# A change to a kernel

A Trainium2 kernel in raw Bass. Each change is traced through the code before it is run; then its result is given, and at the end why.

## The inputs

From the reference program:

~~~python
D_MODEL = 1024
BATCH = 1
SEQ = 256
DEPTH = 1
DEC_BATCH = 8
DEC_SEQ = 1
PAST_LEN = 256
PAGE_SIZE = 128
H_A = 4
DK_A = 128
DV_A = 128
W_A = H_A * DV_A
HGRN_CHUNK = 64
H_B = 4
DK_B = 64
DV_B = 2 * DK_B
QK_B = H_B * 2 * DK_B
W_B = H_B * DV_B
Q_BLOCK = 128
NEG_INF = -1e30
N_EXPERTS = 32
TOP_K = 4
D_FF = D_MODEL
SWIGLU_LIMIT = 7.0
SWIGLU_ALPHA = 1.702
MOE_BLOCK = 128
EPS = 1e-6
IN_SPLITS = (W_A, 2 * W_A, 3 * W_A, 4 * W_A, 4 * W_A + QK_B, 4 * W_A + 2 * QK_B,
             4 * W_A + 2 * QK_B + W_B, 4 * W_A + 2 * QK_B + W_B + D_MODEL)
D_IN = 4 * W_A + 2 * QK_B + W_B + 2 * D_MODEL
kernel_name = 'hgrn2_diffattn_moe_decoder_step'
~~~

The reference program's inputs, by name, type and shape:

~~~text
x_prompt: float32 [1, 256, 1024]
x_sample: float32 [8, 1, 1024]
cache_k: float32 [1, 20, 128, 4, 128]
cache_v: float32 [1, 20, 128, 4, 128]
state_hgrn: float32 [1, 8, 4, 128, 128]
page_table: int32 [8, 2]
c_prompt: float32 [1, 1024]
c_sample: float32 [8, 1024]
w_mod: float32 [1, 1024, 6144]
b_mod: float32 [1, 6144]
g_pre_mix: float32 [1, 1024]
g_post_mix: float32 [1, 1024]
g_pre_ffn: float32 [1, 1024]
g_post_ffn: float32 [1, 1024]
w_in: float32 [1, 1024, 5632]
hgrn_lb: float32 [2, 512]
g_hgrn: float32 [1, 4, 128]
lam_q1: float32 [1, 64]
lam_k1: float32 [1, 64]
lam_q2: float32 [1, 64]
lam_k2: float32 [1, 64]
g_subln: float32 [1, 128]
w_proj_a: float32 [1, 512, 1024]
w_proj_b: float32 [1, 512, 1024]
w_out: float32 [1, 1024, 1024]
w_router: float32 [1, 1024, 32]
b_router: float32 [1, 32]
w_gate_up: float32 [1, 32, 1024, 2048]
b_gate_up: float32 [1, 32, 2048]
w_down: float32 [1, 32, 1024, 1024]
b_down: float32 [1, 32, 1024]
~~~

## The kernel

This version passes the check below. Parts that the changes do not touch are left out, as marked.

~~~python
import math
from contextlib import ExitStack
import numpy as np
import concourse.bass as bass
from concourse import mybir
F32 = mybir.dt.float32
BF16 = mybir.dt.bfloat16
I32 = mybir.dt.int32
U32 = mybir.dt.uint32
ALU = mybir.AluOpType
ACT = mybir.ActivationFunctionType
AX = mybir.AxisListType.X
P = 128
D = 1024
KC = D // P
TP = 256
NS = 8
T = TP + NS
NCH = 3
# ... lines 20 to 22 left out
CHUNK = 64
NHC = TP // CHUNK
# ... lines 25 to 27 left out
E = 32
TOPK = 4
M = 32
MAXB = E + T * TOPK // M + 1
# ... lines 32 to 43 left out
CONST_WIDTHS = [("ident", 128), ("ones", 128), ("tri", 128), ("iota_slot", M), ("iota_e", E), ("onehot_e", E),
                ("steps", 9), ("slot", 1), ("causal", 128), ("bias", H * 384), ("scan", T),
                ("sbias", PAST + 1), ("pair", 32), ("selt", NS), ("maps", 2), ("lamc", 2)]
CONST = {}
_at = 0
for _n, _w in CONST_WIDTHS:
    CONST[_n] = (_at, _w)
    _at += _w
NCONST = _at
def constants():
    c = np.zeros((P, NCONST), np.float32)
    def put(name, a):
        at, w = CONST[name]
        c[: a.shape[0], at:at + w] = a
    p = np.arange(P)
    put("ident", np.eye(P))
# ... lines 60 to 71 left out
    put("scan", np.tile((np.arange(T) % CHUNK != 0) & (np.arange(T) < TP), (P, 1)))
# ... lines 73 to 80 left out
    put("onehot_e", (p[:, None] % E == np.arange(E)[None, :]).astype(np.float32))
# ... lines 82 to 106 left out
AUX = {n: i for i, n in enumerate(AUX_ORDER)}
# ... lines 108 to 110 left out
def build(nc, a, o):
    ctx = ExitStack()
    with ctx:
# ... lines 114 to 116 left out
        def S(name):
            if name not in sems:
                sems[name] = ctx.enter_context(nc.semaphore(name))
            return sems[name]
# ... lines 121 to 124 left out
        at = 12 * SLOT
# ... lines 126 to 140 left out
        cst = sb("cst", [P, NCONST])
# ... lines 142 to 164 left out
        PB = [ctx.enter_context(nc.psum_tensor(f"PB{i}", [P, 512], F32)) for i in range(8)]
        def C(name, rows=P):
            at, w = CONST[name]
            return cst[0:rows, at:at + w]
        ident = C("ident")
        def late_tile(i, n=H * T):
            return late[:, i * H * T:i * H * T + n]
        AQ, FG, LN, GC, KK, KD, ET, OA, OB = (
# ... lines 173 to 178 left out
        at = base + 4096 + H * T
# ... lines 180 to 210 left out
        bias_t = gates[0:E, 3 * D:4 * D]
        wr = sb("wr", [P, KC, E])
        wrA = C("scan")[:, 0:KC * E].rearrange("p (k e) -> p k e", k=KC)
        br = sb("br", [P, E])
        VC, VG1, VG2, VLB, VGA, VGB, NV = 0, 72, 80, 88, 96, 100, 101
        at += H * T
        assert at + 612 <= 8 * SLOT
        ssm = late[:, at:at + 612]
        sS = ssm[:, 0:128].rearrange("p (g r) -> p g r", g=NPG)
        sP = ssm[0:64, 128:128 + PAST + 1]
        sC = ssm[0:64, 388:420]
        sD = ssm[:, 420:516]
        self_prod = ssm[:, 516:548].rearrange("p (b h) -> p b h", b=NS)
        self_lhs = ssm[:, 548:612]
        self_lhs4 = self_lhs.rearrange("p (b h m) -> p b h m", b=NS, h=H)
        sPb = att_even[0:64, 0, 0:P]
        sm = {}
        at = 0
        for n, w in (("ssq", 3), ("rs", 3), ("lb", 12), ("omlb", 4), ("lam", 8), ("egl", 16), ("nm", 16),
                     ("l", 16), ("r", 16), ("snm", 1), ("sl", 1), ("sr", 1), ("top", 24), ("idx", 24),
                     ("idf", 24), ("ge", 12), ("gs", 3), ("gr", 3), ("g", 12), ("grel", 12),
                     ("nb", 32), ("incl", 32), ("cmp", 32), ("first", NCH), ("y2", 6), ("vaT", 32), ("vbT", 32),
                     ("osa", 32), ("osb", 32), ("gsl", 1), ("coef", 1), ("s2", 6), ("rs2", 3), ("lcon", 2 * E)):
            sm[n] = (at, w)
            at += w
        assert at <= 672, at
        def sv(n, lo=0, hi=None, rows=P, r0=0):
            s, w = sm[n]
            return small[r0:rows, s + lo:s + (w if hi is None else hi)]
        mo = {}
        modf = mod[:, :, :].rearrange("p g n -> p (g n)")
        attf = att_even[:, :, :].rearrange("p m n -> p (m n)")
        dead, _w = CONST["bias"]
# ... lines 244 to 249 stand in the diff
        b_down = [modf[:, 0:512], gpost[:, :]]
        gate_T = wr[:, :, :].rearrange("p k e -> p (k e)")[:, 0:NCH * E]
        mo["xT"] = cst[:, dead:dead + 256]
        mo["actT"] = cst[:, dead + 256:dead + 512]
        onehot = cst[:, dead + 512:dead + 896].rearrange("p (c k e) -> p c k e", c=NCH, k=TOPK)
        mask = cst[:, dead + 896:dead + 992].rearrange("p (c e) -> p c e", c=NCH)
        lg = cst[:, dead + 992:dead + 1088].rearrange("p (c e) -> p c e", c=NCH)
        picked = cst[:, dead + 1088:dead + 1472].rearrange("p (c k e) -> p c k e", c=NCH, k=TOPK)
        place = mo["Pm"].rearrange("p (c e) -> p c e", c=NCH)
        ytile = cst[:, dead:dead + D]
        mo["eqG"] = cst[:, dead + 1088:dead + 1472]
        mo["Pg"] = cst[:, dead + 512:dead + 608]
        square = modf[:, 0:D]
        ysq = modf[:, 0:512]
        ffn_scale = [(0, D, gates[:, 0:D])]
        ffn_shift = [(0, 512, tok[:, :]), (512, D, gpost[:, :])]
        ffn_scale_s = [(0, 768, attf[0:NS, :]), (768, D, C("sbias", NS)[:, 0:256])]
        ffn_shift_s = [(0, 512, modf[0:NS, 1024:1536]), (512, D, gpre[0:NS, :])]
        x1r = big[:, 3 * UNIT:3 * UNIT + NCH * D].rearrange("p (c d) -> p c d", c=NCH)
        g2r = big[:, 4 * UNIT:4 * UNIT + 2 * D].rearrange("p (s d) -> p s d", s=2)
        outr = big[:, 5 * UNIT:5 * UNIT + NCH * D].rearrange("p (c d) -> p c d", c=NCH)
        acc_of = {(0, 0): PB[0], (0, 1): PB[1], (1, 0): PB[2], (1, 1): PB[3]}
        GU = PB[4]
        DN, MISC, ACC2 = (PB[5 + ((AUX["pos"] + 1) + i) % 3] for i in range(3))
        def acc(c, half):
            return acc_of[c, half][:, :]
        def unit_slot(n):
            if n % NSLOT == NSLOT - 1:
                return hTG[:, 0:UNIT]
            return big[:, (n % NSLOT) * UNIT:(n % NSLOT + 1) * UNIT]
        def unit_landed(n):
            return S(f"w{n % NSLOT}_landed"), 16 * (n // NSLOT + 1)
        def slot(i):
# ... lines 283 to 300 left out
        def _(sp):
# ... lines 302 to 310 left out
            for dst, src in ((vrows[VC:VC + 8, :], a["c_prompt"].rearrange("a (k p) -> (a k) p", p=P)),
                             (vrows[VC + 8:VC + 72, :], a["c_sample"].rearrange("a (k p) -> (a k) p", p=P)),
                             (ident, a["consts"][:, 0:P])):
# ... lines 314 to 372 left out
            for j in range(4):
                cols = slice(j * 256, (j + 1) * 256)
# ... lines 375 to 382 left out
        def _(pool):
# ... lines 384 to 469 left out
            pool.tensor_copy(sel[:, :], C("onehot_e", 96)).then_inc(S("sel_ready"), 1)
# ... lines 471 to 475 left out
            for j in range(4):
                for half in range(2):
                    pool.dma_start(b_down[half][32 * j:32 * j + 32, :], a["b_down"][0, :, half * 512:(half + 1) * 512]
# ... lines 479 to 483 left out
        def _(pe):
# ... lines 485 to 494 left out
            def tr(out, in_, n=P):
                return pe.transpose(out, in_, ident[0:n, 0:n])
# ... lines 497 to 510 left out
            def mods_after(u, half):
                for _ in range(MODS_AFTER[2 * IN_ORDER.index(u) + half]):
# ... lines 513 to 539 left out
            def in_tok(u, *between):
                names = IN_NAMES[u]
                banks = [proj_bank(n) for n in names]
                for half in range(2):
                    w = unit("in", u, half)
                    for c in range(2):
                        for k in range(KC):
                            mm = pe.matmul(banks[c][:, half * 256:(half + 1) * 256], hT[:, k, c * P:(c + 1) * P],
                                           w[:, k * 256:(k + 1) * 256], start=(k == 0), stop=(k == KC - 1))
                        if half:
                            mm.then_inc(S("proj_full"), 1)
                        for step in between[3 * half + c]:
                            step[0](*step[1:])
                    for k in range(KC):
                        j = k % 4
                        mm = pe.matmul(banks[2][32 * j:32 * j + 32, half * 256:(half + 1) * 256], hT[:, k, T - 32:T],
                                       w[:, k * 256:(k + 1) * 256], start=(k < 4), stop=(k >= 4))
                    mm.then_inc(S("proj_full" if half else "tok_half"), 1)
                    mods_after(u, half)
                    for step in between[3 * half + 2]:
# ... lines 560 to 610 left out
            def value_rows(name):
# ... lines 612 to 614 left out
                full(pe.matmul(bank[0:NS, :], C("selt"), tok[:, :], start=True, stop=True))
            def value_cols(name):
                bank = begin(name)
                for h in range(H):
                    mm = pe.matmul(bank[:, h * NS:(h + 1) * NS], tok[:, h * P:(h + 1) * P], C("selt"),
# ... lines 620 to 656 left out
            def sample_scores():
# ... lines 658 to 663 left out
                full(pe.matmul(bank[0:64, PAST:PAST + 1], self_lhs, C("ones")[:, 0:1], start=True, stop=True))
# ... lines 665 to 680 left out
            def sample_outputs():
                bank = begin("sv")
                pe.wait_ge(S("vals_ready"), 1)
                for h in range(H):
                    mm = pe.matmul(bank[:, h * NS:(h + 1) * NS], vals[:, h * P:(h + 1) * P],
                                   C("onehot_e")[:, h:E:H], start=True, stop=True)
                full(mm)
            def state_outputs():
                bank = begin("so")
                pe.wait_ge(S("vals_ready"), 2)
                for h in range(H):
                    mm = pe.matmul(bank[:, h * NS:(h + 1) * NS], vals[:, h * P:(h + 1) * P],
                                   C("onehot_e")[:, 0:NS], start=True, stop=True)
                full(mm)
            def head_sums(branch, sq):
                for i in range(3):
                    bank = begin(f"n{branch}{i}")
                    pe.wait_ge(S(f"sq{branch}_ready"), 1)
                    full(pe.matmul(bank[:, 0:352], C("ones"), sq[:, i * 352:(i + 1) * 352], start=True, stop=True))
# ... lines 700 to 717 left out
            in_tok(6, [(rows_from, "qs", QT, slice(TP, T), NS)],
                   [(rows_from, "tok0", KT_, slice(0, P), P)],
                   [(rows_from, "tok1", KT_, slice(P, 2 * P), P)],
                   [(rows_from, "toks", KT_, slice(TP, T), NS)],
# ... lines 722 to 730 left out
            in_T(8, [(chunk_update, 0), (value_rows, "vas"), (sample_values, 1)],
                 [(chunk_update, 1), (rows_from, "kks", KK, slice(TP, T), NS)],
# ... lines 733 to 794 left out
            out_rows(0, 0).then_inc(S("yo_full"), 1)
            pe.wait_ge(S("yt_ready"), 2)
            for i in range(2):
                full(pe.matmul(begin(f"ys{i}")[0:NS, :], C("selt"), ytile[:, i * 512:(i + 1) * 512],
                               start=True, stop=True))
            out_rows(0, 1).then_inc(S("yo_full"), 1)
            x1_T(2, 0, "xs")
            out_rows(1, 0).then_inc(S("yo_full"), 1)
            x1_T(0, 2, "xa0", "xa1")
            logits(2)
            out_rows(1, 1).then_inc(S("yo_full"), 1)
            logits(0)
            x1_T(1, 4, "xb0", "xb1")
            logits(1)
            bank = begin("pos")
            for c, blocks in ((2, (2,)), (0, (2, 0)), (1, (2, 0, 1))):
                for b in blocks:
                    pe.wait_ge(S("mask_ready"), CHUNKS.index(b) + 1)
                    mm = pe.matmul(bank[:, c * E:(c + 1) * E], C("tri") if b == c else C("ones"), mask[:, b, :],
                                   start=(b == blocks[0]), stop=(b == blocks[-1]))
            full(mm)
            for b in CHUNKS:
                mm = pe.matmul(GU[:, 0:E], C("ones"), mask[:, b, :], start=(b == 2), stop=(b == 1))
            mm.then_inc(S("totals_full"), 1)
            def zero(bank, n):
                pe.matmul(bank[:, 0:n], zeros[:, :], biases[:, 0:n], start=True, stop=False)
            def down_biases():
                pe.wait_ge(S("bdown_loaded"), 16 * 8)
                pe.wait_ge(S("gate_T_ready"), 1)
                for c in range(2):
                    for half in range(2):
                        for j in range(4):
                            rows = slice(32 * j, 32 * j + 32)
                            pe.matmul(acc(c, half)[rows, :], gate_T[rows, c * E:(c + 1) * E], b_down[half][rows, :],
                                      start=False, stop=False, tile_position=(32 * j, 32 * j))
                for j in range(4):
                    pe.matmul(ACC2[32 * j:32 * j + 32, 0:256], gate_T[0:32, 2 * E:3 * E],
                              b_down[j // 2][0:32, (j % 2) * 256:(j % 2 + 1) * 256],
                              start=False, stop=False, tile_position=(0, 32 * j))
            def groups(row):
                return row.rearrange("p (t u h j c) -> p t j h u c", t=2, u=2, h=2, j=2)
            def gather():
                for c in range(NCH):
                    for j in range(4):
                        by_row = xn[:, c, :].rearrange("t (u g i r) -> t g u r i", u=4, g=4, r=2)[:, j]
                        mm = pe.matmul(MISC[32 * j:32 * j + 32, 0:256], mo["Pm"][:, c * M:(c + 1) * M],
                                       by_row, start=(c == 0), stop=(c == NCH - 1))
                mm.then_inc(S("gathered"), 1)
# ... lines 843 to 858 stand in the diff
                    n = rows_of[c]
                    for j in range(4):
                        mm = pe.matmul(GU[32 * j:32 * j + 32, c * P:c * P + n], mo["Pg"][0:n, c * M:(c + 1) * M],
                                       ident[0:n, 0:n], start=True, stop=True, tile_position=(0, 32 * j))
                mm.then_inc(S("gates_turned"), 1)
            pe.wait_ge(S("zeros_ready"), 1)
            pe.wait_ge(S("sel_ready"), 1)
            for c in range(2):
                for half in range(2):
                    zero(acc(c, half), 512)
            pe.wait_ge(S("P_ready"), 1)
            pe.wait_ge(S("h2_ready"), NCH + 2)
            gather()
            pe.wait_ge(S("aux_free"), AUX["rt1"] + 1)
            zero(ACC2, 256)
            pe.wait_ge(S("tab_ready"), 1)
            for e in range(E):
                if e == 2:
                    down_biases()
                first = pe.value_load(tab[0:1, e:e + 1], min_val=0, max_val=MAXB)
                last = pe.value_load(tab[0:1, e + 1:e + 2], min_val=1, max_val=MAXB)
                with pe.Fori(first, last) as b:
                    pe.wait_ge(S("xT_ready"), b + 1)
                    pe.wait_ge(S("pgT_ready"), b + 1)
                    for j in range(4):
                        pe.matmul(GU[32 * j:32 * j + 32, :], sel[:, e:e + 1].to_broadcast([96, M]), groups(biases[:, :])[:, j // 2, j % 2],
                                  start=True, stop=False)
                    for u in range(4):
                        pe.wait_ge(*unit_landed(e * NU + u))
                        w = unit_slot(e * NU + u)
                        for r in range(2):
                            for j in range(4):
                                mm = pe.matmul(GU[32 * j:32 * j + 32, :], mo["xT"][:, (2 * u + r) * M:(2 * u + r + 1) * M],
                                               groups(w[:, r * 2 * D:(r + 1) * 2 * D])[:, j // 2, j % 2],
                                               start=False, stop=(u == 3 and r == 1))
                        mm.then_inc(S("w_used"), 1)
                    pe.wait_ge(S("P_ready"), b + 2)
                    pe.wait_ge(S("y_ready"), b + 1)
                    gather()
                    scatter_prompt(False)
                    scatter_samples(False)
                    pe.wait_ge(S("pg_ready"), b + 1)
                    pe.wait_ge(S("gu_free"), b + 1)
                    pe.wait_ge(S("sig_ready"), b + 1)
                    gates_T()
                    pe.wait_ge(S("actT_ready"), b + 1)
                    for u in range(2):
                        pe.wait_ge(*unit_landed(e * NU + 4 + u))
                        w = unit_slot(e * NU + 4 + u)
                        for r in range(4):
                            for half in range(2):
                                j = 2 * half + r % 2
                                mm = pe.matmul(DN[32 * j:32 * j + 32, :], mo["actT"][:, (4 * u + r) * M:(4 * u + r + 1) * M],
                                               w[:, r * D + half * 512:r * D + (half + 1) * 512],
                                               start=(u == 0 and r < 2), stop=(u == 1 and r >= 2))
                        mm.then_inc(S("w_used"), 1)
# ... lines 915 to 923 stand in the diff
            mm.then_inc(S("samples_summed"), 1)
        @block.scalar
        def _(act):
            chain = {}
            def do(ins, sem="act_link"):
                chain[sem] = chain.get(sem, 0) + 1
                ins.then_inc(S(sem), 1)
                act.wait_ge(S(sem), chain[sem])
            for dst, src in ((vrows[VG1:VG1 + 8, :], a["g_pre_mix"].rearrange("a (k p) -> (a k) p", p=P)),
                             (vrows[VG2:VG2 + 8, :], a["g_pre_ffn"].rearrange("a (k p) -> (a k) p", p=P)),
                             (vrows[VLB:VLB + 8, :], a["hgrn_lb"].rearrange("a (k p) -> (a k) p", p=P)),
                             (vrows[VGA:VGA + 4, :], a["g_hgrn"][0]),
                             (vrows[VGB:VGB + 1, :], a["g_subln"])):
                act.dma_start(dst, src).then_inc(S("small_loaded"), 16)
            act.dma_start(x[0:NS, 2, :], a["x_sample"][:, 0, :]).then_inc(S("x_loaded"), 16)
            act.wait_ge(S("vt_ready"), 1)
            do(act.activation(VTs[:, 0:72], VT[:, 0:72], ACT.Sigmoid), "csig_ready")
            act.wait_ge(S("x_loaded"), 32)
            act.wait_ge(S("ssq_zero"), 1)
            for c in range(NCH):
                n = rows_of[c]
                do(act.activation(hTf[0:n, 0:D], x[0:n, c, :], ACT.Square,
                                  accum_out=sv("ssq", c, c + 1, n)))
            do(act.activation(sv("rs"), sv("ssq"), ACT.Sqrt, scale=1.0 / D, bias=eps[:, :]), "rms_ready")
            act.wait_ge(S("vt_ready"), 2)
            do(act.activation(sv("lb", 4, 12), sv("lb", 4, 12), ACT.Exp), "lbe_ready")
            for k in range(KC):
                act.wait_ge(S("aux_full"), AUX[f"xt{k}"] + 1)
                act.wait_ge(S("aux_free"), AUX[f"xt{k}"])
                do(act.activation(hT[:, k, :], aux(f"xt{k}")[:, 0:T], ACT.Copy))
                act.nop().then_inc(S("aux_free"), 1)
            def bank(name):
                i = PROJ[name]
                act.wait_ge(S("proj_full"), i + 1)
                return PB[i % 4]
            def take(dst, name, j, func=ACT.Copy, **kw):
# ... lines 960 to 967 left out
            def take_rows(name, dst):
                for c in range(2):
                    do(act.activation(dst[:, c, :], bank(f"{name}{c}")[:, :], ACT.Copy), "proj_free")
                if name == "va":
                    act.wait_ge(S("aux_full"), AUX["vbT"] + 1)
                do(act.activation(tok[:, :], bank(f"{name}s")[:, :], ACT.Copy), "proj_free")
            for j in range(H):
                take(QT, "bq", j, scale=0.125)
                if j == 0:
                    act.dma_start(cst[:, P:], a["consts"][:, P:]).then_inc(S("cst_loaded"), 16)
# ... lines 978 to 1017 left out
            do(act.activation(sP, sP, ACT.Exp, bias=sv("snm", rows=64), accum_out=sv("sl", rows=64)), "sp_ready")
# ... lines 1019 to 1034 left out
            for i in range(3):
# ... lines 1036 to 1038 left out
                act.nop().then_inc(S("aux_free"), 1)
# ... lines 1040 to 1050 left out
            def x1T_copy(c, i, name):
                act.wait_ge(S("aux_full"), AUX[name] + 1)
                do(act.activation(hT[:, 4 * i:4 * i + 4, c * P:(c + 1) * P],
                                  aux(name)[:, :].rearrange("p (k t) -> p k t", k=4), ACT.Copy), f"x1T{c}_copied")
                act.nop().then_inc(S("aux_free"), 1)
            act.wait_ge(S("rows_stored"), 144)
            for step, c in enumerate(CHUNKS):
                n = rows_of[c]
                y_square(c, 0)
                if c == 1:
                    act.wait_ge(S("aux_free"), AUX["xa0"])
                    for i in range(2):
                        x1T_copy(0, i, f"xa{i}")
                y_square(c, 1)
                act.wait_ge(S("squares_summed"), 2 * step + 1)
                do(act.activation(sv("rs", c, c + 1, n), sv("rs", c, c + 1, n), ACT.Sqrt, scale=1.0 / D,
                                  bias=eps[0:n, :]), "roots_ready")
                for i in range(2):
                    act.wait_ge(S("x1_half"), 2 * step + i + 1)
                    cols = slice(i * 512, (i + 1) * 512)
                    do(act.activation(square[0:n, cols], x[0:n, c, cols], ACT.Square,
                                      accum_out=sv("s2", 2 * c + i, 2 * c + i + 1, n)), "squares_ready")
                act.wait_ge(S("squares_summed"), 2 * step + 2)
                do(act.activation(sv("rs2", c, c + 1, n), sv("rs2", c, c + 1, n), ACT.Sqrt, scale=1.0 / D,
                                  bias=eps[0:n, :]), "roots_ready")
                if c == 1:
                    act.wait_ge(S("aux_free"), AUX["xb1"])
                    x1T_copy(1, 1, "xb1")
            for step, c in enumerate(CHUNKS):
                n = rows_of[c]
                act.wait_ge(S("top_ready"), step + 1)
                do(act.activation(sv("ge", 4 * c, 4 * c + 4, n), sv("top", 8 * c, 8 * c + 4, n), ACT.Exp,
                                  bias=sv("gr", c, c + 1, n), accum_out=sv("gs", c, c + 1, n)), "ge_ready")
            act.wait_ge(S("tab_ready"), 1)
            nblocks = act.value_load(tab[0:1, E:E + 1], min_val=1, max_val=MAXB)
            with act.Fori(0, nblocks) as b:
                act.wait_ge(S("w_used"), b * NU + 4)
                act.activation(mo["sig"], GU[0:64, :], ACT.Sigmoid, scale=ALPHA).then_inc(S("sig_ready"), 1)
# ... lines 1089 to 1095 stand in the diff
            act.wait_ge(S("scattered"), nblocks + 2)
            for c in range(2):
                for half in range(2):
                    do(act.activation(outr[:, c, half * 512:(half + 1) * 512], acc(c, half), ACT.Square,
                                      accum_out=sv("y2", 2 * c + half, 2 * c + half + 1)), "m2_ready")
                act.wait_ge(S("m2_summed"), c + 1)
                do(act.activation(sv("rs", c, c + 1), sv("ssq", c, c + 1), ACT.Sqrt, scale=1.0 / D,
                                  bias=eps[:, :]), "mrms_ready")
            act.wait_ge(S("samples_summed"), 1)
            do(act.activation(sv("rs", 2, 3), GU[:, 0:1], ACT.Sqrt, scale=1.0 / D, bias=eps[:, :]), "mrms_ready")
            act.wait_ge(S("first_ready"), 1)
            act.dma_start(o[0][0, 0:P, :], outr[:, 0, :]).then_inc(S("out_stored"), 16)
            act.wait_ge(S("final_ready"), 1)
            act.dma_start(o[0][0, P:TP, :], outr[:, 1, :]).then_inc(S("out_stored"), 16)
            act.wait_ge(S("final_ready"), 2)
            for j in range(2, 4):
                act.dma_start(o[1][:, 0, j * 256:(j + 1) * 256], outr[32 * j:32 * j + NS, 2, 0:256]
                              ).then_inc(S("samples_stored"), 16)
            act.wait_ge(S("out_stored"), 16 * 4)
            act.wait_ge(S("samples_stored"), 16 * 4)
            act.wait_ge(S("tok_stored"), 16 * 3)
            act.wait_ge(S("st_stored"), 16)
            for h in range(2):
                act.wait_ge(S(f"s0_{h}_stored"), 32)
        @block.vector
        def _(dve):
            chain = {}
            def do(ins, sem="dve_link"):
                chain[sem] = chain.get(sem, 0) + 1
                ins.then_inc(S(sem), 1)
                dve.wait_ge(S(sem), chain[sem])
            def bank(name):
                dve.wait_ge(S("aux_full"), AUX[name] + 1)
# ... lines 1129 to 1136 left out
            def copy(out, in_, sem="dve_link"):
                do(dve.tensor_copy(out, in_), sem)
# ... lines 1139 to 1142 left out
            copy(VT[:, 0:NV], bank("vt")[:, 0:NV])
            dve.nop().then_inc(S("aux_free"), 1)
            dve.nop().then_inc(S("vt_ready"), 1)
# ... lines 1146 to 1149 left out
            dve.nop().then_inc(S("vt_ready"), 1)
# ... lines 1151 to 1158 left out
            dve.nop().then_inc(S("xn_ready"), 1)
            def mod_rows(g):
# ... lines 1161 to 1173 left out
                dve.nop().then_inc(S("mod_free"), 1)
# ... lines 1175 to 1179 left out
            def shift_cols(SH, b4, kind):
                src = b4.rearrange("p (q j r) -> p j q r", q=4, j=4)[:, 2 * kind:2 * kind + 2, :, 0:9]
                for j in range(2):
                    copy(SH[:, 4 * j:4 * j + 4, :], src[:, j])
            def free():
                dve.nop().then_inc(S("aux_free"), 1)
# ... lines 1186 to 1204 left out
            dve.nop().then_inc(S("lam_dots"), 1)
            dve.wait_ge(S("bias_loaded"), 16)
            ts(bias_f[:, D:2 * D], bias_f[:, D:2 * D], 1.0, None, ALU.add)
            for i in range(2):
                cols = slice(i * D, (i + 1) * D)
                for part in range(3):
                    copy(biases[32 * part:32 * part + 32, cols], bias_f[:, cols])
                    if part < 2:
                        copy(bias_t, biases[32 * part:32 * part + 32, cols])
                        tt(bias_f[:, cols], bias_f[:, cols], bias_t, ALU.subtract)
            def rows_out(name, dst, ready=None):
                copy(dst, bank(name)[0:dst.shape[0], 0:dst.shape[1]])
                free()
                if ready:
                    dve.nop().then_inc(S(ready), 1)
            def query(b):
# ... lines 1221 to 1225 left out
                dve.nop().then_inc(S("k_used"), 1)
            def biased(h, m):
                i = 2 * h + m
                b = bank(f"sc{h}{m}")
                at, _w = CONST["bias"]
                s = att[h % 2]
                tt(s[:, m, :], b[:, 0:384], cst[:, at + h * 384:at + (h + 1) * 384], ALU.add)
# ... lines 1233 to 1235 left out
                dve.nop().then_inc(S("s_ready"), 1)
            def difference(h):
# ... lines 1238 to 1245 left out
                dve.nop().then_inc(S("pd_ready"), 1)
            def probs(h):
                copy(pr(h), bank(f"pt{h}")[:, 0:384])
                free()
            def out_b(h):
                copy(OB[:, h, 0:TP], bank(f"ob{h}")[:, 0:TP])
                free()
            def out_a(h):
                copy(OA[:, h, 0:TP], bank(f"oa{h}")[:, 0:TP])
# ... lines 1255 to 1286 left out
            dve.nop().then_inc(S("f_ready"), 1)
# ... lines 1288 to 1291 left out
            for h in range(H):
                do(dve.tensor_tensor_scan(GC[:, h, :], C("scan"), LN[:, h, :], 0.0, ALU.mult, ALU.add))
            dve.nop().then_inc(S("gc_ready"), 1)
            probs(1)
            for h in range(H):
                last = GC[:, h, CHUNK - 1:TP:CHUNK].unsqueeze(2).to_broadcast([P, NHC, CHUNK])
                tt(LN[:, h, 0:TP].rearrange("p (c t) -> p c t", c=NHC), last,
                   GC[:, h, 0:TP].rearrange("p (c t) -> p c t", c=NHC), ALU.subtract)
            dve.nop().then_inc(S("gd_ready"), 1)
# ... lines 1301 to 1304 left out
            dve.nop().then_inc(S("hg_qk"), 1)
# ... lines 1306 to 1309 left out
            for m in range(2):
                ts(self_lhs4[:, :, :, m], self_prod, C("maps")[:, m:m + 1], None, ALU.mult)
            dve.nop().then_inc(S("self_ready"), 1)
            out_b(1)
            tt(sP, bank("ss")[0:64, 0:PAST + 1], C("sbias", 64), ALU.add)
            free()
            do(dve.tensor_reduce(sv("snm", rows=64), sP, AX, ALU.max, negate=True))
            dve.nop().then_inc(S("ss_ready"), 1)
            dve.wait_ge(S("egl_ready"), 1)
            tt(LN[:, :, 0:TP], LN[:, :, 0:TP], KK[:, :, 0:TP], ALU.mult)
            dve.nop().then_inc(S("hg_k2"), 1)
# ... lines 1321 to 1324 left out
            do(dve.reciprocal(sv("sr", rows=64), sv("sl", rows=64)))
            lamc = C("lamc", 64)
            stt(sv("coef", rows=64), lamc[:, 1:2], sv("lam", 4, 5, 64), lamc[:, 0:1], ALU.mult, ALU.add)
            tt(sv("sr", rows=64), sv("sr", rows=64), sv("coef", rows=64), ALU.mult)
            ts(sC, C("pair", 64), sv("sr", rows=64), None, ALU.mult)
            copy(sPb, sP[:, PAST:PAST + 1].to_broadcast([64, P]))
            dve.nop().then_inc(S("pair_ready"), 1)
            for c in range(2):
                copy(ET_rows[:, c, :], bank(f"kt{c}")[:, :], "k2_rows")
                free()
            copy(sD, bank("pd")[:, 0:96])
            free()
            copy(own_cols, sD[:, 0:64].rearrange("p (g b h) -> p b g h", g=NPG, b=NS), "spread_ready")
            dve.wait_ge(S("gsig_ready"), 1)
            tt(agT[:, :, :], agT[:, :, :], OA[:, :, :], ALU.mult)
            for c in range(2):
                b = bank(f"as{c}")
                for h in range(H):
                    do(dve.copy_predicated(A_rows[:, c, h, :], C("causal").bitcast(U32), b[:, h * P:(h + 1) * P]))
                free()
            def chunk_state(c):
                b = bank(f"kv{c}")
                for h in range(H):
                    kv = b[:, h * P:(h + 1) * P]
                    if c == 0:
                        copy(SA[:, 0, h, :], kv)
# ... lines 1351 to 1354 left out
            def diagonal(h):
                tt(vm, vas[:, h * P:(h + 1) * P].unsqueeze(1).to_broadcast([NS, NS, P]),
                   ident[0:NS, 0:NS].unsqueeze(2).to_broadcast([NS, NS, P]), ALU.mult, "vm_ready")
            def sample_state(h):
# ... lines 1359 to 1366 left out
                dve.nop().then_inc(S("s0_ready"), 1)
            def head_sum(branch, msf):
                for i in range(3):
                    cols = slice(i * 352, (i + 1) * 352)
                    ts(msf[:, cols], bank(f"n{branch}{i}")[:, 0:352], 1.0 / DV, None, ALU.mult)
                    free()
                dve.nop().then_inc(S("ms_ready"), 1)
            def head_norm(branch, OT, ms, msf):
# ... lines 1375 to 1380 left out
                dve.nop().then_inc(S("oF_ready"), 1)
            chunk_state(0)
            copy(vas[:, :], bank("vas")[0:NS, :])
# ... lines 1384 to 1386 left out
            copy(tok[0:NS, :], bank("kks")[0:NS, :])
# ... lines 1388 to 1391 left out
            dve.nop().then_inc(S("state_ready"), 1)
# ... lines 1393 to 1398 left out
            copy(vals, PB[4][:, :], "vals_ready")
            do(dve.memset(queries, 0.0))
            copy(own_queries, AQ[:, :, TP:T].rearrange("p h b -> p b h"), "spread_ready")
# ... lines 1402 to 1407 left out
            dve.nop().then_inc(S("ob_ready"), 1)
# ... lines 1409 to 1420 left out
            copy(vals, PB[4][:, :], "vals_ready")
            b = bank("so")
            copy(OA[:, :, TP:T], b[:, 0:H * NS].rearrange("p (h b) -> p h b", h=H))
            free()
            dve.nop().then_inc(S("oa_ready"), 1)
# ... lines 1426 to 1445 left out
            for i in range(2):
                copy(ytile[:, i * 512:(i + 1) * 512], PB[2 + i][:, :], "yt_ready")
            def y_gain(c, i):
# ... lines 1449 to 1451 left out
                cols = slice(i * 512, (i + 1) * 512)
# ... lines 1453 to 1456 left out
            def residual(c):
# ... lines 1458 to 1462 left out
                for i in range(2):
                    cols = slice(i * 512, (i + 1) * 512)
                    stt(x[0:n, c, cols], xn[0:n, c, cols], sv("rs", c, c + 1, n), x[0:n, c, cols], ALU.mult, ALU.add,
                        "x1_half")
                dve.nop().then_inc(S("x1_ready"), 1)
# ... lines 1468 to 1474 left out
            def h2_rows(c):
# ... lines 1476 to 1481 left out
                dve.nop().then_inc(S("h2_ready"), 1)
            def read_logits(c):
                n = rows_of[c]
                at = E if c == 2 else 0
                stt(lg[0:n, c, :], bank(f"rt{c}")[0:n, 0:E], sv("rs2", c, c + 1, n), sv("lcon", at, at + E, n),
# ... lines 1487 to 1489 left out
            def route(c):
                n = rows_of[c]
                do(dve.max(sv("top", 8 * c, 8 * c + 8, n), lg[0:n, c, :]))
                ts(sv("gr", c, c + 1, n), sv("top", 8 * c, 8 * c + 1, n), -1.0, None, ALU.mult)
                dve.nop().then_inc(S("top_ready"), 1)
                do(dve.max_index(sv("idx", 8 * c, 8 * c + 8, n).bitcast(U32), sv("top", 8 * c, 8 * c + 8, n), lg[0:n, c, :]))
                copy(sv("idf", 8 * c, 8 * c + 8, n), sv("idx", 8 * c, 8 * c + 8, n).bitcast(U32))
                tt(onehot[0:n, c, :, :], C("iota_e", n).unsqueeze(1).to_broadcast([n, TOPK, E]),
# ... lines 1498 to 1504 left out
            do(dve.memset(cst[:, dead + 512:dead + 1088], 0.0))
# ... lines 1506 to 1512 left out
            dve.nop().then_inc(S("xsT_ready"), 1)
# ... lines 1514 to 1522 left out
            copy(hT[:, 0:4, P:2 * P], bank("xb0")[:, :].rearrange("p (k t) -> p k t", k=4), "x1T1_ready")
# ... lines 1524 to 1529 left out
            iota = C("iota_slot").unsqueeze(1).to_broadcast([P, NCH * TOPK, M])
            eq3 = mo["eq"].rearrange("p (g m) -> p g m", m=M)
            g3 = sv("grel").unsqueeze(2).to_broadcast([P, NCH * TOPK, M])
            ge3 = sv("ge").unsqueeze(2).to_broadcast([P, NCH * TOPK, M])
            eq_sum = mo["eq"].rearrange("p (c k m) -> p c m k", c=NCH, k=TOPK)
            P3 = mo["Pm"].rearrange("p (c m) -> p c m", c=NCH)
            eqG3 = mo["eqG"].rearrange("p (g m) -> p g m", m=M)
            eqG_sum = mo["eqG"].rearrange("p (c k m) -> p c m k", c=NCH, k=TOPK)
            Pg3 = mo["Pg"].rearrange("p (c m) -> p c m", c=NCH)
            pos = bank("pos")[:, 0:NCH * E].rearrange("p (c e) -> p c e", c=NCH)
            stt(sv("first"), pos[:, :, 0], 1.0, mask[:, :, 0], ALU.add, ALU.mult)
            do(dve.scalar_tensor_tensor(P3, C("iota_slot").unsqueeze(1).to_broadcast([P, NCH, M]), 1.0,
                                        sv("first").unsqueeze(2).to_broadcast([P, NCH, M]), ALU.add, ALU.is_equal), "P_ready")
            over = mo["eq"][:, 0:9 * E].rearrange("p (e s) -> p e s", e=E)
            dve.wait_ge(S("totals_full"), 1)
            tt(over, GU[:, 0:E].unsqueeze(2).to_broadcast([P, E, 9]),
               C("steps").unsqueeze(1).to_broadcast([P, E, 9]), ALU.is_gt)
            do(dve.tensor_reduce(sv("nb"), over, AX, ALU.add))
            do(dve.tensor_tensor_scan(sv("incl"), C("ones")[:, 0:E], sv("nb"), 0.0, ALU.mult, ALU.add))
            do(dve.memset(tab[0:1, :], 0))
            copy(tab[0:1, 1:E + 1], sv("incl", rows=1))
            ts(used_tab[0:1, :], sv("incl", rows=1), -1.0, float(NU), ALU.add, ALU.mult)
            dve.nop().then_inc(S("tab_ready"), 1)
            dve.wait_ge(S("gathered"), 1)
            dve.transpose(mo["xT"], MISC[:, 0:256]).then_inc(S("xT_ready"), 1)
            do(dve.memset(mo["y"], 0.0), "y_ready")
            do(dve.memset(mo["PgT"], 0.0), "pgT_ready")
            dve.nop().then_inc(S("gates_turned"), 1)
            tt(sv("cmp"), sv("incl"), sv("nb"), ALU.subtract)
            stt(place, sv("cmp").unsqueeze(1).to_broadcast([P, NCH, E]), float(M), pos, ALU.mult, ALU.add)
            free()
            tt(picked, onehot, place.unsqueeze(2).to_broadcast([P, NCH, TOPK, E]), ALU.mult)
            do(dve.tensor_reduce(sv("g", 0, 2 * TOPK), picked[:, 0:2, :, :].rearrange("p c k e -> p (c k) e"), AX, ALU.add))
            do(dve.tensor_reduce(sv("g", 2 * TOPK, 3 * TOPK, NS), picked[0:NS, 2, :, :], AX, ALU.add))
            copy(sv("grel"), sv("g"))
            do(dve.tensor_tensor(eq3, iota, g3, ALU.is_equal))
            for step, c in enumerate(CHUNKS):
                n = rows_of[c]
                dve.wait_ge(S("ge_ready"), step + 1)
                do(dve.reciprocal(sv("gs", c, c + 1, n), sv("gs", c, c + 1, n)))
                ts(sv("ge", 4 * c, 4 * c + 4, n), sv("ge", 4 * c, 4 * c + 4, n), sv("gs", c, c + 1, n), None, ALU.mult)
                pick = picked[:, c, :, :]
                tt(pick[0:n], onehot[0:n, c, :, :], sv("ge", 4 * c, 4 * c + 4, n).unsqueeze(2).to_broadcast([n, TOPK, E]), ALU.mult)
                do(dve.tensor_reduce(lg[0:n, c, :], pick[0:n].rearrange("p k e -> p e k"), AX, ALU.add))
            do(dve.transpose(gate_T, lg.rearrange("p c e -> p (c e)")), "gate_T_ready")
            nblocks = dve.value_load(tab[0:1, E:E + 1], min_val=1, max_val=MAXB)
            with dve.Fori(0, nblocks) as b:
                dve.tensor_tensor(eqG3, eq3, ge3, ALU.mult).then_inc(S("eqG_ready"), 1)
                dve.tensor_scalar(sv("grel"), sv("grel"), float(-M), None, ALU.add).then_inc(S("grel_moved"), 1)
                dve.wait_ge(S("eqG_ready"), b + 1)
                dve.wait_ge(S("grel_moved"), b + 1)
                dve.tensor_tensor(eq3, iota, g3, ALU.is_equal).then_inc(S("eq_ready"), 1)
                dve.wait_ge(S("eq_ready"), b + 1)
                dve.wait_ge(S("gathered"), b + 1)
                dve.tensor_reduce(P3, eq_sum, AX, ALU.add).then_inc(S("P_ready"), 1)
                dve.wait_ge(S("gates_turned"), b + 1)
                dve.tensor_reduce(Pg3, eqG_sum, AX, ALU.add).then_inc(S("pg_ready"), 1)
                dve.wait_ge(S("w_used"), b * NU + 4)
                dve.tensor_scalar(mo["lin"], GU[64:128, :], 1.0 + LIMIT, 1.0 - LIMIT, ALU.min, ALU.max
                                  ).then_inc(S("lin_ready"), 1)
                dve.wait_ge(S("lin_ready"), b + 1)
                dve.wait_ge(S("sig_ready"), b + 1)
                dve.scalar_tensor_tensor(mo["lin"], GU[0:64, :], LIMIT, mo["lin"], ALU.min, ALU.mult
                                         ).then_inc(S("gu_free"), 1)
                dve.wait_ge(S("gu_free"), b + 1)
                for h in range(2):
                    cols = slice(h * 256, (h + 1) * 256)
                    mm = dve.scalar_tensor_tensor(act_rows[64 * h:64 * h + 64, :], mo["sig"][:, cols], SIG_MAX,
                                                  mo["lin"][:, cols], ALU.min, ALU.mult)
                mm.then_inc(S("act_ready"), 1)
                dve.wait_ge(S("act_ready"), b + 1)
                dve.transpose(mo["actT"].rearrange("p (k m) -> p k m", m=M),
# ... lines 1602 to 1607 stand in the diff
                dve.wait_ge(S("m2_ready"), 2 * c + 3)
                tt(sv("ssq", c, c + 1), sv("y2", 2 * c, 2 * c + 1), sv("y2", 2 * c + 1, 2 * c + 2), ALU.add,
                   "m2_summed")
                dve.wait_ge(S("mrms_ready"), c + 1)
                do(dve.reciprocal(sv("rs", c, c + 1), sv("rs", c, c + 1)))
                for half in range(2):
                    cols = slice(half * 512, (half + 1) * 512)
                    stt(outr[:, c, cols], acc(c, half), sv("rs", c, c + 1), g2r[:, 0, cols], ALU.mult, ALU.mult)
                if c == 0:
                    dve.nop().then_inc(S("scaled"), 1)
                else:
                    tt(outr[:, c, :], outr[:, c, :], x1r[:, c, :], ALU.add)
                    dve.nop().then_inc(S("final_ready"), 1)
            dve.wait_ge(S("mrms_ready"), 3)
            do(dve.reciprocal(sv("rs", 2, 3), sv("rs", 2, 3)))
            stt(outr[:, 2, 0:256], ACC2[:, 0:256], sv("rs", 2, 3), g2r[:, 1, 0:256], ALU.mult, ALU.mult)
            tt(outr[:, 2, 0:256], outr[:, 2, 0:256], x1r[:, 2, 0:256], ALU.add)
            dve.nop().then_inc(S("final_ready"), 1)
_INS = ["x_prompt", "x_sample", "cache_k", "cache_v", "state_hgrn", "page_table", "c_prompt", "c_sample",
        "w_mod", "b_mod", "g_pre_mix", "g_post_mix", "g_pre_ffn", "g_post_ffn", "w_in", "hgrn_lb", "g_hgrn",
        "lam_q1", "lam_k1", "lam_q2", "lam_k2", "g_subln", "w_proj_a", "w_proj_b", "w_out",
        "w_router", "b_router", "w_gate_up", "b_gate_up", "w_down", "b_down"]
_OUTS = [(1, TP, D), (NS, 1, D), (1, 1, TP, H, DV), (1, 1, TP, H, DV), (1, 1, H, P, DV),
         (1, NS, 1, H, DV), (1, NS, 1, H, DV), (1, NS, H, P, DV)]
def kernel(**inputs):
    import concourse.bacc as bacc
    from concourse.bass_utils import run_bass_kernel_spmd
    nc = bacc.Bacc("TRN2", target_bir_lowering=False, num_devices=1)
    arrays, aps = {}, {}
    given = {n: np.ascontiguousarray(inputs[n]) for n in _INS}
    given["consts"] = constants()
    for name, v in given.items():
        arrays[f"in_{name}"] = v
        aps[name] = nc.dram_tensor(f"in_{name}", v.shape, mybir.dt.from_np(v.dtype), kind="ExternalInput").ap()
# ... lines 1642 to 1645 left out
~~~

## The check

Each version is built for the chip and then run in the instruction-level simulator with its race detector on. The run must end, and the outputs must be finite and agree with the reference within bounds. A version can fail by a data race, a semaphore race, a deadlock, NaN or inf, wrong values, a read of memory that it has not written, or a refusal by the build. The simulator fills memory that was never written with NaN and refuses most reads of bytes that still belong to an earlier tile.

## Change 1, to the kernel above

~~~diff
--- before.py
+++ after.py
@@ -244,6 +244,7 @@
         mo["glu"], mo["lin"], mo["sig"] = (modf[0:64, i * 512:(i + 1) * 512] for i in range(3))
         act_rows = modf[:, 2 * 512:2 * 512 + 256]
         mo["y"] = tok[:, :]
+        mo["y_part"] = cst[:, CONST["scan"][0] - 64:CONST["scan"][0] + 448]
         mo["eq"] = attf[:, 0:NCH * TOPK * M]
         mo["Pm"] = attf[:, 384:384 + NCH * M]
         mo["PgT"] = attf[:, 480:480 + T]
@@ -843,16 +844,16 @@
             def scatter_prompt(last, chunks=(0, 1)):
                 for c in chunks:
                     for half in range(2):
-                        mm = pe.matmul(acc(c, half), mo["PgT"][64 * half:64 * half + 64, c * P:(c + 1) * P],
-                                       mo["y"][64 * half:64 * half + 64, :], start=False, stop=last,
-                                       tile_position=(64 * half, 0))
+                        rows = slice(64 * half + 32 * c, 64 * half + 32 * c + 32)
+                        mm = pe.matmul(acc(c, half), mo["PgT"][rows, c * P:(c + 1) * P], mo["y"][rows, :],
+                                       start=False, stop=last, tile_position=(64 * half + 32 * c, 0))
                 return mm
             def scatter_samples(last):
                 for j in range(4):
-                    rows = slice(64 * (j // 2), 64 * (j // 2) + 64)
+                    rows = slice(32 * j, 32 * j + 32)
                     mm = pe.matmul(ACC2[32 * j:32 * j + NS, 0:256], mo["PgT"][rows, TP:T],
                                    mo["y"][rows, (j % 2) * 256:(j % 2 + 1) * 256], start=False, stop=last,
-                                   tile_position=(64 * (j // 2), 32 * j))
+                                   tile_position=(32 * j, 32 * j))
                 mm.then_inc(S("scattered"), 1)
             def gates_T():
                 for c in range(NCH):
@@ -915,9 +916,9 @@
             nblocks = pe.value_load(tab[0:1, E:E + 1], min_val=1, max_val=MAXB)
             pe.wait_ge(S("y_ready"), nblocks + 1)
             pe.wait_ge(S("pgT_ready"), nblocks + 1)
-            scatter_prompt(True, (0,))
+            pe.matmul(GU[0:32, 0:P], C("onehot_e"), ident, start=True, stop=True)
             scatter_samples(True)
-            scatter_prompt(True, (1,)).then_inc(S("scattered"), 1)
+            scatter_prompt(True).then_inc(S("scattered"), 1)
             pe.wait_ge(S("m2_ready"), 1)
             for j in range(4):
                 mm = pe.matmul(GU[32 * j:32 * j + 32, 0:1], C("onehot_e"), sv("y2", 4, 5), start=True, stop=True)
@@ -1089,7 +1090,8 @@
                 act.wait_ge(S("gates_turned"), b + 2)
                 act.activation(mo["PgT"], GU[:, 0:T], ACT.Copy).then_inc(S("pgT_ready"), 1)
                 act.wait_ge(S("w_used"), b * NU + NU)
-                act.activation(mo["y"], DN[:, :], ACT.Copy).then_inc(S("y_ready"), 1)
+                act.wait_ge(S("y_ready"), b + 1)
+                act.activation(mo["y_part"], DN[:, :], ACT.Copy).then_inc(S("y_copied"), 1)
             do(act.activation(sv("sl"), eps[:, :], ACT.Sqrt))
             act.wait_ge(S("scattered"), nblocks + 1)
             do(act.activation(outr[:, 2, 0:256], ACC2[:, 0:256], ACT.Square, accum_out=sv("y2", 4, 5)), "m2_ready")
@@ -1602,6 +1604,11 @@
                               act_rows.rearrange("p (u i r) -> p u r i", u=2, r=4)).then_inc(S("actT_ready"), 1)
                 dve.wait_ge(S("gathered"), b + 2)
                 dve.transpose(mo["xT"], MISC[:, 0:256]).then_inc(S("xT_ready"), 1)
+                dve.wait_ge(S("y_copied"), b + 1)
+                for j in range(4):
+                    rows, other = slice(32 * j, 32 * j + 32), slice(32 * (j ^ 1), 32 * (j ^ 1) + 32)
+                    mm = dve.tensor_tensor(mo["y"][rows, :], DN[rows, :], mo["y_part"][other, :], ALU.add)
+                mm.then_inc(S("y_ready"), 1)
             dve.wait_ge(S("x1_back"), 80)
             dve.wait_ge(S("g2_loaded"), 80)
             for c in range(2):
~~~

### Trace

1. The diff, in order.
 - New name `mo["y_part"]`: cst columns scan-64 to scan+448, 128 rows, 512 wide.
 - `scatter_prompt`: K drops from 64 to 32 rows, start 64*half+32*c, row tile to match; writes PB0 to PB3.
 - `scatter_samples`: rows 32j, tile (32j, 32j), bank ACC2.
 - PE tail: a throwaway matmul into GU[0:32, 0:128], then the samples, then all prompt chunks; `scattered` is touched.
 - ACT: waits `y_ready`, copies DN to y_part, increments the new `y_copied`.
 - DVE: waits `y_copied`, four adds DN + y_part into y, increments `y_ready`.

2. Where y_part lies. Widths: ident 0-128, ones to 256, tri to 384, iota_slot (M=32) to 416, iota_e to 448, onehot_e to 480, steps to 489, slot to 490, causal to 618. bias is H*384; with four heads it spans 618-2154. scan (264) ends at 2418, sbias (257) at 2675, pair at 2707, selt at 2715, maps and lamc at 2719. So y_part is 2090 to 2602, inside cst. `dead` is 618, and `eqG`/`picked` end at dead+1472 = 2090. They touch y_part but share no byte. onehot_e, selt, iota_slot and ident lie outside.

3. Does y_part overwrite something still needed? It covers the end of bias (attention scores, read long before), scan (prefix scan, then `wrA` at 2154-2410 for the router) and sbias (`ffn_scale_s` at 2418-2674, rows 0-7). The first write is ACT trip 0, behind `w_used >= NU`. Those increments come from PE matmuls issued after `logits(...)`, and matmuls complete in program order by the Trainium skill's TensorE page. PE has also waited `h2_ready >= NCH+2` before the loop, covering the row scaling that reads sbias. The body of `h2_rows` is partly left out, but its closing nop signals `h2_ready`. No printed loop line reads these columns. Nothing live is hit.

4. The arithmetic. DN quadrant j = 2*half + r%2 holds half j//2 of y, with even r on even j and odd r on odd j. Formerly K=64 summed both quadrants. Now y[32j] = DN[32j] + y_part[32(j^1)]: for j=0, rows 0-31 plus 32-63, half 0 complete; for j=3, rows 96-127 plus 64-95, half 1 complete. Every quadrant holds the full sum of its half.

5. Does each scatter take exactly one copy? Prompt (c, half) uses rows 0, 64, 32, 96 for (0,0), (0,1), (1,0), (1,1); each start lies in its half. Samples: j=0,1 use half 0 with columns 0 and 256; j=2,3 half 1. `gates_T` puts the same transposed Pg into GU rows 32j for all four j, so PgT's quadrants are identical and any of them serves. The sum is counted once. In trip 0, y and PgT are zero from the memsets. Values hold.

6. `y_ready` counts. The memset through `do` gives 1. DVE trip b gives b+2, on the fourth add only. All increments now come from DVE. PE trip b waits b+1: trip 0 needs 1, trip 1 needs 2, a middle trip 10 needs 11, the tail needs nblocks+1, which trip nblocks-1 supplies. The increment on the last add covers the first three because VectorE's queue is strict FIFO per the Trainium skill's PSUM page; the adds have disjoint outputs and none reads another's result.

7. Can ACT overwrite y_part while DVE reads it? ACT trip b waits `y_ready >= b+1`, which DVE trip b-1 posts after all its reads. Trip 0 meets the memset's 1. DVE trip b waits `y_copied >= b+1`, reached by ACT trip b alone. Closed on both sides.

8. Can DVE write y while the PE still reads it? The scatters of trip b precede the down matmuls of trip b in PE order. ACT waits `w_used >= b*NU+NU` before its copy, and DVE waits for that copy. The chain PE to ACT to DVE orders it.

9. DN as a bank. ACT reads it after `w_used`; DVE reads only after `y_copied`, which the activation itself posts on completion, so the two engines never meet in the bank. The PE's next DN write, in trip b+1, follows its wait `y_ready >= b+2`, which comes after both reads. No collision.

10. Is there a wait cycle? In trip b, DVE needs `gathered >= b+2` before `y_copied`. PE posts that after `P_ready >= b+2` and `y_ready >= b+1`, both posted earlier by DVE. PE then needs `pg_ready`, `gu_free`, `sig_ready` and `actT_ready`, all before DVE's new wait. PE finishes the down matmuls, ACT copies, DVE adds. ACT's own wait is for the previous trip's value. The next trip starts free.

11. Legality of the adds. in0 is PSUM at 32j, in1 SBUF at 32(j^1), output SBUF at 32j, 32 partitions each, 512 fp32 wide. The Trainium skill's VectorE page makes two SBUF inputs in different quadrants the hang case and the compiler's refusal; here only one input is SBUF. One PSUM input is allowed. The existing `act_rows[64 * h:64 * h + 64, :]` writes rows 64-127 from rows 0-63, so shifted starts between input and output are already built. Whether the builder wants equal starts of a PSUM and an SBUF input is not stated.

12. Row tiles. K=32 at rows 0/32/64/96 with 128 output columns is the 4x row packing the TensorE page describes. The four prompt matmuls go to four different banks. In ACC2, row tiles 32j write quadrants j, disjoint; the PSUM page measured collisions per bank and quadrant. `down_biases` has the same (32j, 32j) shape into one bank.

13. The tail. The throwaway matmul overwrites GU after `pgT_ready >= nblocks+1`, so ACT's last GU read is over, and `gu_free` and `sig_ready` were waited in the loop. Its operands are live constants of 128 rows. It clears bits in GU only; the later GU matmuls use start=True. `scattered` reaches nblocks+1 with the samples and nblocks+2 with acc(1,1), and in-order completion covers all four prompt banks. ACT's ACC2 square runs while the PE writes PB0-3, different banks.

14. Forecast. No fault was found on any schedule. The riskiest new access is DVE's mixed read of DN and y_part; its ordering is closed by `dve.wait_ge(S("y_copied"), b + 1)` together with `act.wait_ge(S("y_ready"), b + 1)`. The residual doubt is a builder rule on differing input start partitions. A pass is expected.

Verdict before the run: it passes the check (chance of passing: 86 in 100).

### Result

The version failed with a data race.

~~~text
PsumBankConflict: PSUM bank conflict (core 0): PE WRITE(PB7) and the earlier PE WRITE(PB7) both use PSUM bank 7, partitions 32-63, and nothing orders them: the earlier instruction is PE instruction #1053 and engine PE is only synchronized with PE instructions through #1035. PSUM collision: two Tensor Engine matmuls from different row tiles (stationary operands at SBUF partitions 32 and 0, tiling mode 32x32) write the same PSUM bank quadrant (partitions 32-39 and 32-63) without ordering. The PE array runs different row tiles of one tiling mode concurrently; on trn2 this is NRT error 1004 (PSUM_COLLISION) at 4 or more fp32 columns per matmul and silently wrong sums at 1-2 columns.
Prior Instruction I-3289 :  PE Matmult out=[dt.float32@PB7_set+16384:[[512, 8], [1, 256]]] in=[dt.float32@tok_set+16640:[[512, 32], [1, 256]], dt.float32@att_set+25312:[[768, 32], [1, 8]]] start_tensor_calc=False stop_tensor_calc=False tile_size=(32, 32) tile_position=(32, 32) 
Current Instruction I-3347 :  PE Matmult out=[dt.float32@PB7_set+16384:[[512, 32], [1, 256]]] in=[dt.float32@mod_set+256:[[1536, 32], [1, 256]], dt.float32@wr_set+64:[[256, 32], [1, 32]]] start_tensor_calc=False stop_tensor_calc=False tile_size=(32, 32) tile_position=(0, 32) 
~~~

## Trying a fix

Both writes go to PB7, which is ACC2. The prior one is `scatter_samples`, j=1: operands at partition 32, tile (32, 32), output partitions 32-39. The current one is `down_biases`, j=1: operands at partition 0, tile (0, 32), output 32-63. The change cut the scatter's K from 64 to 32, so both now run in mode 32x32, from different row tiles, and no wait on the scatter's completion stands between them. The same holds for j=2 and 3, and for the next scatter after `down_biases`. A repair must cover both directions. Gates cannot move to row tile j, since `gate_T` holds sample gates only in rows 0-31. Its other rows there are transposed zeros from the memset over `lg`, so a full 128-row contraction gives the same sum with one row tile. The acc scatters keep mode 32x128.

~~~diff
--- before.py
+++ after.py
@@ -830,6 +830,6 @@
                                       start=False, stop=False, tile_position=(32 * j, 32 * j))
                 for j in range(4):
-                    pe.matmul(ACC2[32 * j:32 * j + 32, 0:256], gate_T[0:32, 2 * E:3 * E],
-                              b_down[j // 2][0:32, (j % 2) * 256:(j % 2 + 1) * 256],
+                    pe.matmul(ACC2[32 * j:32 * j + 32, 0:256], gate_T[:, 2 * E:3 * E],
+                              b_down[j // 2][:, (j % 2) * 256:(j % 2 + 1) * 256],
                               start=False, stop=False, tile_position=(0, 32 * j))
             def groups(row):
~~~

The sample biases now run in mode 128x32, as `gates_T` does for full chunks, so they share no tiling mode with the 32x32 scatters before or after them. All 128 rows of `b_down` are covered by `bdown_loaded` at 128. The added products are zero if no left-out line writes chunk 2 of `lg` beyond row 7, which is likely. No count or space changes. A later fault hidden by this one remains the main doubt. Chance of passing: 86 in 100.

The patched version passed the check.

The run confirms that the race is gone and the values hold; the patched version was not run on a chip. By the message's one-mode rule it cures the fault, adding no wait and keeping the whole change. That the sample columns of `gate_T` are zero in rows 32-127 rests on the printed memset and on left-out lines that were not seen. "Gates cannot move to row tile j" holds only for `gate_T` as it is filled: a copy of the sample gates into its other quadrants would allow it.

## Why change 1 failed

Rule, from the message and the PSUM page: two row tiles of one tiling mode must not write one bank and quadrant unordered. Before the change the scatter had K=64 (64x32), so the modes differed; the page's AWS quotation has no mode limit.

Chip, not run: an overlap at 256 columns would raise error 1004. But 12 `gates_T`, 16 down and 16 prompt bias matmuls stand between the pair, and the TensorE page has matmuls complete in program order, so real overlap is unclear.

The trace in hindsight. Step 12 went wrong: "`down_biases` has the same (32j, 32j) shape into one bank." That holds only for its `acc(c, half)` matmuls. The `ACC2` loop, printed beside the changed functions, had `tile_position=(0, 32 * j)`.

The step compared the four scatter matmuls with each other and used `down_biases` as a precedent, instead of asking whether its writes to the same bank use the same row tile. Listing every writer of `ACC2` with its row tile and mode would have shown the mismatch for j=1, 2 and 3.

Step 14's "No fault was found on any schedule" falls with it. The doubt left in step 11, about different start partitions of the PSUM and SBUF inputs, is answered for the build and the simulator: the patched version keeps those adds. The column sums of step 2 recount correctly.

To carry over. When a change alters K or the row tile of a matmul, list every other matmul that writes the same PSUM bank and quadrant, with its row tile and tiling mode. A pair that used to differ in mode can become two row tiles of one mode, which then needs the same row tile, a different mode again, another bank or quadrant, or an ordering.
